# A change to a kernel

A Trainium2 kernel in Tile. Each change is traced through the code before it is run; then its result is given, and at the end why.

## The inputs

From the reference program:

~~~python
D_MODEL = 1024
BATCH = 1
SEQ = 1024
DEPTH = 1
D_MIX = 2 * D_MODEL
CONV_W = D_MIX // 4
CONV_K = 31
RET_W = D_MIX // 4
RET_HEADS = 4
RET_HD = RET_W // RET_HEADS
RET_CHUNK = 128
MLA_W = D_MIX // 2
MLA_HEADS = 8
MLA_V_HD = MLA_W // MLA_HEADS
MLA_NOPE = 128
MLA_ROPE = 64
MLA_Q_RANK = 384
MLA_KV_RANK = 256
ATTN_BLOCK = 128
ROPE_BASE = 10000.0
EPS = 1e-6
OFF_RET = 2 * CONV_W
OFF_QLAT = OFF_RET + 3 * RET_W
OFF_KVLAT = OFF_QLAT + MLA_Q_RANK
OFF_KROPE = OFF_KVLAT + MLA_KV_RANK
OFF_GATE = OFF_KROPE + MLA_ROPE
N_IN = OFF_GATE + D_MIX
SPLIT_POINTS = (OFF_RET, OFF_QLAT, OFF_KVLAT, OFF_KROPE, OFF_GATE)
kernel_name = "hybrid_conv_retention_mla_encoder"
_drawn_inputs = setup_inputs
def setup_inputs(seed: int = 0) -> dict:
    key = jax.random.key(seed)
    ks = jax.random.split(key, 16)
    f32 = jnp.float32
    nrm = lambda k, shape, s: jax.random.normal(k, shape, f32) * s
    base_logit = jnp.log(2.0 ** (5.0 + jnp.arange(RET_HEADS, dtype=f32)) - 1.0)
    return {
        "x": nrm(ks[0], (BATCH, SEQ, D_MODEL), 1.0),
        "norm_g": 1.0 + nrm(ks[1], (DEPTH, D_MODEL), 0.02),
        "w_in": nrm(ks[2], (DEPTH, D_MODEL, N_IN), D_MODEL ** -0.5),
        "conv_dw_w": nrm(ks[3], (DEPTH, CONV_K, CONV_W), CONV_K ** -0.5),
        "conv_dw_b": nrm(ks[4], (DEPTH, CONV_W), 0.02),
        "conv_ln_g": 1.0 + nrm(ks[5], (DEPTH, CONV_W), 0.02),
        "conv_ln_b": nrm(ks[6], (DEPTH, CONV_W), 0.02),
        "ret_decay_logit": base_logit[None, None, :] + nrm(ks[7], (DEPTH, 2, RET_HEADS), 0.1),
        "mla_qa_g": 1.0 + nrm(ks[8], (DEPTH, MLA_Q_RANK), 0.02),
        "mla_w_uq": nrm(ks[9], (DEPTH, MLA_Q_RANK, MLA_HEADS * (MLA_NOPE + MLA_ROPE)), MLA_Q_RANK ** -0.5),
        "mla_kva_g": 1.0 + nrm(ks[10], (DEPTH, MLA_KV_RANK), 0.02),
        "mla_w_ukv": nrm(ks[11], (DEPTH, MLA_KV_RANK, MLA_HEADS * (MLA_NOPE + MLA_V_HD)), MLA_KV_RANK ** -0.5),
        "w_out": nrm(ks[12], (DEPTH, D_MIX, D_MODEL), D_MIX ** -0.5),
        "final_g": 1.0 + nrm(ks[13], (D_MODEL,), 0.02),
    }
def setup_inputs(seed=0):
    import zlib
    import numpy as np
    out = dict(_drawn_inputs(seed))
    spreads = {}
    factors = {'norm_g': 4.117,
     'conv_dw_b': 8.0,
     'conv_ln_g': 8.0,
     'conv_ln_b': 8.0,
     'mla_qa_g': 8.0,
     'mla_kva_g': 8.0,
     'final_g': 2.739}
    for name, (base, spread) in spreads.items():
        noise = np.random.default_rng([zlib.crc32(name.encode()), seed]).standard_normal(out[name].shape)
        drawn = base * np.exp(spread * noise) if base else spread * noise
        out[name] = __import__('jax').numpy.asarray(drawn.astype(out[name].dtype))
    for name, factor in factors.items():
        out[name] = (out[name] * factor).astype(out[name].dtype)
    return out
~~~

## The kernel

This version passes the check below. Parts that the changes do not touch are left out, as marked.

~~~python
from contextlib import ExitStack
import numpy as np
import concourse.bass as bass
import concourse.tile as tile
from concourse import bass_isa, mybir
F32 = mybir.dt.float32
F32R = mybir.dt.float32r
AF = mybir.ActivationFunctionType
ALU = mybir.AluOpType
AX = mybir.AxisListType
ADD, SUB, MUL, MAX = ALU.add, ALU.subtract, ALU.mult, ALU.max
P = 128
S = 1024
D = 1024
KT = D // P
HS = 512
CONV_K = 31
HALO = CONV_K // 2
NC_CONV = 4
RH = 4
C = 128
NCH = S // C
MH = 8
QT = 3
KVT = 2
NG = 16
EPS = 1e-6
KSCALE = 128.0 ** -0.5
SM_SCALE = 192.0 ** -0.5
UW = 256
NU = 21
VH_BUFS = 10
K_BUFS, Q_BUFS = 4, 2
P_BUFS, PT_BUFS = 2, 3
NWA = 5
NYA = 5
LTB = 3
PRO = ["up", "pp", "pp", "pv", "S", "S", "up", "pp"]
MAIN2 = ["pp", "pp"]
BG2 = ["qk", "up", "qk", "up", "qk", "pv"]
T18, T19 = 8, 8
XN = [4, 1, 1, 1, 1, 1, 1, 1]
LASTC = [(0, 0, 256), (1, 0, HS), (0, 256, HS)]
SQD = (7,)
W2_BUFS = 11
NWARM = 12
POOL_SPLIT = range(4, 18)
V_G, V_CW, V_CB, V_LG, V_LB, V_QG, V_KG = 0, 8, 132, 136, 140, 144, 147
NV = 149
def body(tc, xT, x, w_in, w_uqn, w_uqr, w_uk, w_uv, w_out, vecs, decay, final_g,
         t_ret, t_mla, t_idx, t_iota, idm, out):
    nc = tc.nc
    act, dve, pool, pe, sp = nc.scalar, nc.vector, nc.gpsimd, nc.tensor, nc.sync
    def stt(eng, o, a, s, b, op0, op1):
        eng.scalar_tensor_tensor(o, a, s, b, op0=op0, op1=op1)
    def tt(eng, o, a, b, op):
        eng.tensor_tensor(o, a, b, op=op)
    def split_l(eng, lo, src, hi, scale=1.0):
        stt(eng, lo, src, scale, hi.bitcast(F32), MUL, SUB)
    root = ExitStack()
    const = root.enter_context(tc.tile_pool(name="const", bufs=1, side="left"))
    psx = ExitStack()
    psp = [psx.enter_context(tc.tile_pool(name="psum", bufs=1, space=bass.MemoryType.PSUM))]
    PSB = {"qk": 3, "pp": 2, "pv": 1, "up": 2}
    cnt = [0]
    def ps(tag, w=HS):
        cnt[0] += 1
        return psp[0].tile([P, w], F32, name=f"ps{cnt[0]}", tag=tag, bufs=PSB[tag])
    MAIN = ["qk", "pp", "qk", "pp", "qk"]
    BG = ["up", "up", "pv"]
    rr = {"m": 0, "b": 0}
    def ps_main():
        rr["m"] += 1
        return ps(MAIN[rr["m"] % len(MAIN)])
    def ps_bg():
        rr["b"] += 1
        return ps(BG[rr["b"] % len(BG)])
    def mk(pl, shape, dt=F32, tag=None, bufs=None):
        cnt[0] += 1
        kw = {} if bufs is None else {"bufs": bufs}
        return pl.tile(shape, dt, name=f"{tag}{cnt[0]}", tag=tag, **kw)
    r_dram = tc.dram_tile([S], F32, name="r_dram")
    g_dram = [tc.dram_tile([P, S], F32, name=f"g_dram{i}") for i in range(NG)]
    y_dram = [tc.dram_tile([P, S], F32, name=f"y_dram{i}") for i in range(NG)]
    l_dram = [tc.dram_tile([P, S], F32, name=f"l_dram{i}") for i in range(QT + KVT + 1)]
    vec = mk(const, [P, NV], tag="vec")
    rcol = mk(const, [P, KT], tag="rcol")
    eps_c = mk(const, [P, 8], tag="epsc")
    pool.memset(eps_c, -0.5)
    cwh = mk(const, [P, NC_CONV * CONV_K], tag="cwh")
    ones = mk(const, [P, P], tag="ones")
    pool.memset(ones, 1.0)
    def rsqrt_col(o, a, scale, eps):
        pool.tensor_scalar(o, a, scale, eps, op0=MUL, op1=ADD)
        n = o.shape[-1]
        pool.tensor_tensor(o, o, eps_c[:, :n], op=ALU.pow)
    p1x = ExitStack()
    p1 = p1x.enter_context(tc.tile_pool(name="p1", bufs=1, side="left"))
    xH = [mk(p1, [P, S], F32R, tag=f"xH{k}") for k in range(KT)]
    xL = [mk(p1, [P, S], F32R, tag=f"xL{k}") for k in range(KT)]
    rbc = mk(p1, [P, S], tag="rbc")
    r0x = ExitStack()
    r0 = r0x.enter_context(tc.tile_pool(name="r0", bufs=1, side="right"))
    cvx = ExitStack()
    cv = cvx.enter_context(tc.tile_pool(name="cv", bufs=1, side="right"))
    ssx = mk(cv, [P, S], tag="cm")
    def load_x(k, n):
        tf = mk(cv, [P, S + 2 * HALO], tag="hp", bufs=4)[:, :S]
        g = vec[:, V_G + k:V_G + k + 1]
        for i in range(n):
            c = slice(i * S // n, (i + 1) * S // n)
            sp.dma_start(tf[:, c], xT[k * P:(k + 1) * P, c])
            if k == 0 and i == 0:
                pool.dma_start(vec, vecs)
                w0[0][2](0, 1)
            act.activation(xH[k][:, c], tf[:, c], AF.Identity, scale=g)
            split_l(dve, xL[k][:, c], tf[:, c], xH[k][:, c], g)
        xraw.append(tf)
    def sq_x(k):
        tf = xraw[k]
        if k == 0:
            act.activation(ssx, tf, AF.Square)
        else:
            act.activation(tf, tf, AF.Square)
            tt(dve if k in SQD else pool, ssx, ssx, tf, ADD)
    xraw = []
    def load_w(u, g, steps=()):
        hi = mk(p1, [P, 4, UW], F32R, tag="wh", bufs=4)
        lo = mk(p1, [P, 4, UW], F32R, tag="wl", bufs=4)
        t = mk(p1, [P, 4, UW], tag="wraw", bufs=2)
        def piece(a, b):
            sp.dma_start(t[:, a:b], w_in[u, g, :, a:b])
            act.copy(hi[:, a:b], t[:, a:b])
            split_l(dve, lo[:, a:b], t[:, a:b], hi[:, a:b])
        if steps is None:
            return hi, lo, piece
        sp.dma_start(t, w_in[u, g])
        act.copy(hi, t)
        if u in POOL_SPLIT:
            tt(pool, lo, t, hi.bitcast(F32), SUB)
        else:
            split_l(dve, lo, t, hi)
        return hi, lo
    def load_unit(u):
        pr = [load_w(u, 0), load_w(u, 1)]
        return [(pr[k // 4][0][:, k % 4, :], pr[k // 4][1][:, k % 4, :]) for k in range(KT)]
    def mm3(o, sh, sl, mh, ml, first, last, skip=False):
        pe.matmul(o, sh, mh, start=first, stop=False, skip_group_check=skip)
        pe.matmul(o, sh, ml, start=False, stop=False, skip_group_check=skip)
        pe.matmul(o, sl, mh, start=False, stop=last, skip_group_check=skip)
    a_half = {}
    def ev_conv(ci, hp):
        def ev(t, h, o):
            hs = slice(h * HS, (h + 1) * HS)
            if t == 0:
                a = mk(cv, [P, HS], tag="ca", bufs=4)
                dve.tensor_tensor(a, o, rbc[:, hs], op=MUL)
                a_half[ci, h] = a
            else:
                b = mk(cv, [P, HS], tag="cb", bufs=2)
                dve.tensor_tensor(b, o, rbc[:, hs], op=MUL)
                act.activation(b, b, AF.Tanh, scale=0.5)
                stt(dve, hp[:, HALO + h * HS:HALO + (h + 1) * HS], b, 1.0, a_half[ci, h], ADD, MUL)
        return ev
    def ev_gate(gi):
        def ev(t, h, o):
            hs = slice(h * HS, (h + 1) * HS)
            a = mk(p1, [P, HS], tag="ga", bufs=2)
            dve.tensor_tensor(a, o, rbc[:, hs], op=MUL)
            act.activation(a, a, AF.Silu)
            sp.dma_start(g_dram[gi + t][:, hs], a)
        return ev
    gpool = [p1, "ga", 2]
    def ev_gate_t(gi):
        def ev(t, h, o):
            hs = slice(h * HS, (h + 1) * HS)
            a = mk(gpool[0], [P, HS], tag=gpool[1], bufs=gpool[2])
            gpool[:] = gpool[3:] + gpool[:3]
            stt(dve, a, o, 0.5, rbc[:, hs], MUL, MUL)
            act.activation(o, a, AF.Tanh)
            stt(dve, a, o, 1.0, a, ADD, MUL)
            sp.dma_start(g_dram[gi + t][:, hs], a)
        return ev
    bg = []
    def tick(n):
        while n > 0 and bg:
            g = bg.pop(0)
            try:
                next(g)
                n -= 1
                if g in rrobin:
                    bg.append(g)
                else:
                    bg.insert(0, g)
            except StopIteration:
                pass
    rrobin = []
    def drain():
        tick(1 << 30)
    def run_unit(u, w, ev, nxt, per, hook=None):
        res = None
        for t in range(2):
            for h in range(2):
                o = ps(first8.pop(0)) if first8 else ps_main()
                for k in range(KT):
                    if rrobin:
                        tick((k + 1) * per // KT - k * per // KT)
                    wh, wl = w[k]
                    mm3(o, wh[:, t * P:(t + 1) * P], wl[:, t * P:(t + 1) * P],
                        xH[k][:, h * HS:(h + 1) * HS], xL[k][:, h * HS:(h + 1) * HS],
                        k == 0, k == KT - 1)
                if t == 0 and h == 0 and nxt < NU:
                    res = load_unit(nxt)
                ev(t, h, o)
                if not rrobin:
                    tick(per)
                if hook is not None and t == 0 and h == 0:
                    hook()
        return res
# ... lines 220 to 224 left out
    for i in range(NWARM):
        pe.matmul(oz[:, :P], wz, wz, start=True, stop=True)
    w0 = []
    for k in range(KT):
        if k % 4 == 0:
            w0.append(load_w(0, k // 4, None))
        if k == 1:
            w0[0][2](1, 2)
        elif k > 0 and k % 2 == 0:
            w0[k // 4][2](k % 4, k % 4 + 2)
        load_x(k, XN[k])
        wh, wl = w0[k // 4][0][:, k % 4, :], w0[k // 4][1][:, k % 4, :]
        n = S // 4 if XN[k] == 4 else HS
        for h in range(2):
            for c in range(0, HS, n):
                for t in range(2):
                    c0 = h * HS + c
                    mm3(o4[2 * t + h][:, c:c + n], wh[:, t * P:(t + 1) * P], wl[:, t * P:(t + 1) * P],
                        xH[k][:, c0:c0 + n], xL[k][:, c0:c0 + n], k == 0 and c == 0, k == KT - 1, True)
        if k > 0:
            sq_x(k - 1)
    sq_x(KT - 1)
    dve.tensor_scalar(cwh, vec[:, V_CW:V_CB], 0.5, None, op0=MUL)
    wn = load_unit(1)
    hps, accs = [], []
    for i in range(NC_CONV):
        hp = mk(cv, [P, S + 2 * HALO], tag="hp", bufs=4)
        pool.memset(hp[:, :HALO], 0.0)
        pool.memset(hp[:, HALO + S:], 0.0)
        hps.append(hp)
        accs.append(mk(cv, [P, S], tag="acc", bufs=4))
    def row_rsqrt(ss, scale, eps, o, d):
        col = mk(const, [P, KT], tag="rrc", bufs=2)
        c = ps_bg()
        for n in range(KT):
            pe.matmul(c[:, n:n + 1], ss.rearrange("p (q n) -> p n q", n=KT)[:, n, :], ones[:, 0:1], start=True, stop=True)
        dve.tensor_scalar(col, c[:, :KT], scale, eps, op0=MUL, op1=ADD)
        pool.tensor_tensor(col, col, eps_c[:, :KT], op=ALU.pow)
        sp.dma_start(d.rearrange("(p n) -> p n", n=KT), col)
        if o is not None:
            sp.dma_start(o, d.rearrange("(o s) -> o s", o=1).to_broadcast([P, S]))
    row_rsqrt(ssx, 1.0 / D, EPS, rbc, r_dram)
    sp.dma_start(rcol, r_dram.rearrange("(t p) -> p t", p=P))
    dec = mk(const, [P, 8], tag="dec")
    sp.dma_start(dec, decay.to_broadcast([P, 8]))
    lg = mk(const, [P, 8], tag="lg")
    e1 = mk(const, [P, 8], tag="e1")
    e2 = mk(const, [P, 8], tag="e2")
    e3 = mk(const, [P, 8], tag="e3")
    act.activation(e1, dec, AF.Abs)
    act.activation(e1, e1, AF.Exp, scale=-1.0)
    dve.tensor_scalar(e2, e1, 2.0, None, op0=ADD)
    dve.reciprocal(e2, e2)
    dve.tensor_tensor(e1, e1, e2, op=MUL)
    dve.tensor_tensor(e2, e1, e1, op=MUL)
    NT = 9
    dve.memset(e3, 1.0 / (2 * NT + 1))
    for i in range(NT - 1, -1, -1):
        dve.tensor_tensor(e3, e3, e2, op=MUL)
        dve.tensor_scalar(e3, e3, 1.0 / (2 * i + 1), None, op0=ADD)
    dve.tensor_tensor(e3, e3, e1, op=MUL)
    dve.tensor_scalar(dec, dec, 0.0, None, op0=ALU.min)
    stt(dve, lg, e3, -2.0, dec, MUL, ADD)
    cr_dram = tc.dram_tile([S], F32, name="cr_dram")
    cm = mk(cv, [P, S], tag="cm")
    va = mk(cv, [P, S], tag="va")
    def conv_gen(ci):
        hp, acc = hps[ci], accs[ci]
        wv = cwh[:, ci * CONV_K:(ci + 1) * CONV_K]
        dve.tensor_scalar(acc, hp[:, 0:S], wv[:, 0:1], vec[:, V_CB + ci:V_CB + ci + 1], op0=MUL, op1=ADD)
        yield
        for j in range(1, CONV_K):
            stt(dve, acc, hp[:, j:j + S], wv[:, j:j + 1], acc, MUL, ADD)
            yield
        if ci > 0:
            tt(dve, cm, accs[0] if ci == 1 else cm, acc, ADD)
            yield
# ... lines 302 to 337 left out
        wn = run_unit(u, wn, ev_conv(u, hps[u]), u + 1, 3)
# ... lines 339 to 341 left out
        wn = run_unit(u, wn, ev_gate(2 * (u - 4)), u + 1, 4)
    i2 = mk(const, [P, P], tag="i2")
    sp.dma_start(i2, idm[1])
    lss = mk(cv, [P, S], tag="lss")
    lsk = mk(cv, [P, S], tag="lsk")
    def ev_lat(i0):
        def ev(t, h, o):
            i = i0 + t
            hs = slice(h * HS, (h + 1) * HS)
            a = mk(cv, [P, HS], tag="ca", bufs=4)
            tt(dve, a, o, rbc[:, hs], MUL)
            sp.dma_start(l_dram[i][:, hs], a)
            if i < 5:
                dst = lss if i < QT else lsk
                if i in (0, QT):
                    act.activation(dst[:, hs], a, AF.Square)
                else:
                    sq = mk(cv, [P, HS], tag="cb", bufs=2)
                    act.activation(sq, a, AF.Square)
                    tt(pool, dst[:, hs], dst[:, hs], sq, ADD)
        return ev
    for u in range(8, 11):
        wn = run_unit(u, wn, ev_lat(2 * (u - 8)), u + 1, 4)
    lq_dram = tc.dram_tile([S], F32, name="lq_dram")
    lk_dram = tc.dram_tile([S], F32, name="lk_dram")
    for ss, n, d in ((lss, 384.0, lq_dram), (lsk, 256.0, lk_dram)):
        row_rsqrt(ss, 1.0 / n, EPS, None, d)
    def trig(pl, tag):
        c, s_ = mk(pl, [P, S], tag=tag, bufs=2), mk(pl, [P, S], tag=tag, bufs=2)
        sp.dma_start(c, t_ret[0])
        sp.dma_start(s_, t_ret[1])
        tt(pool, c, c, rbc, MUL)
        tt(pool, s_, s_, rbc, MUL)
        return c, s_
    def ev_rope(dst, tr, tmp):
        cosr, sinr = tr
        def ev(t, h, o):
            hs = slice(h * HS, (h + 1) * HS)
            a, b = tmp()
            dve.tensor_tensor(a, o, cosr[:, hs], op=MUL)
            dve.tensor_tensor(b[0:64], o[64:128], sinr[64:128, hs], op=MUL)
            dve.tensor_tensor(b[64:128], o[0:64], sinr[0:64, hs], op=MUL)
            tt(pool, dst[:, t, hs], a, b, ADD)
        return ev
    def run_v(u, w, nxt, vN, per):
        res = None
        for sp2 in range(4):
            o = ps_main()
            for j in range(2):
                st = 2 * sp2 + j
                for k in range(KT):
                    kk_ = j * KT + k
                    if rrobin:
                        tick((kk_ + 1) * per // 16 - kk_ * per // 16)
                    mm3(o[:, j * UW:(j + 1) * UW], xH[k][:, st * P:(st + 1) * P], xL[k][:, st * P:(st + 1) * P],
                        w[k][0], w[k][1], k == 0, k == KT - 1)
            if sp2 == 0 and nxt < NU:
                res = load_unit(nxt)
            for j in range(2):
                st = 2 * sp2 + j
                act.activation(vN[:, st, :], o[:, j * UW:(j + 1) * UW], AF.Identity, scale=rcol[:, st:st + 1])
            if not rrobin:
                tick(per)
        return res
    kT, qT, vN = [None, None], [None, None], [None, None]
    kT[0], qT[0] = mk(r0, [P, 2, S], tag="k0"), mk(r0, [P, 2, S], tag="q0")
    vN[0] = mk(r0, [P, NCH, UW], tag="v0")
    tr0 = trig(cv, "xn")
    tmp0 = lambda: (mk(cv, [P, HS], tag="ca", bufs=4), mk(cv, [P, HS], tag="ca", bufs=4))
    wn = run_unit(11, wn, ev_rope(kT[0], tr0, tmp0), 12, 4)
    wn = run_unit(12, wn, ev_rope(qT[0], tr0, tmp0), 13, 4)
    wn = run_v(13, wn, 14, vN[0], 4)
    wn = run_unit(14, wn, ev_gate_t(8), 15, 6)
    drain()
    cvx.close()
    rtx = ExitStack()
    rt = rtx.enter_context(tc.tile_pool(name="rt", bufs=1, reuse_waits="tile", side="right"))
    kT[1], qT[1] = mk(rt, [P, 2, S], tag="k1"), mk(rt, [P, 2, S], tag="q1")
    vN[1] = mk(rt, [P, NCH, UW], tag="v1")
    tr1 = trig(rt, "b4")
    ident = mk(const, [P, P], tag="ident")
    sp.dma_start(ident, idm[0])
    def w2():
        return mk(rt, [P, HS], tag="w2", bufs=W2_BUFS)
    big = {"n": 0, "tile": None, "t": 0}
    def w2r(h):
        if h < 2:
            return mk(rt, [P, HS], F32R, tag="w2", bufs=W2_BUFS)
        i = big["n"] % 4
        big["n"] += 1
        if i == 0:
            big["t"] = (big["t"] + 1) % 3
            big["tile"] = mk(r0, [P, 2, S], F32R, tag=("v0", "k0", "q0")[big["t"]])
        return big["tile"][:, i // 2, i % 2 * HS:(i % 2 + 1) * HS]
# ... lines 436 to 443 left out
    act.activation(gC, lg, AF.Exp, scale=float(C))
# ... lines 445 to 460 left out
        for hf in range(2):
# ... lines 462 to 495 left out
        for hf in range(2):
# ... lines 497 to 551 left out
    wn = run_unit(15, wn, ev_rope(kT[1], tr1, tmp1), 16, 5)
    wn = run_unit(16, wn, ev_rope(qT[1], tr1, tmp1), 17, 5)
    wn = run_v(17, wn, 18, vN[1], 5)
    rrobin += [ret_gen(2), ret_gen(3)]
    bg += rrobin[1:]
    wn = run_unit(18, wn, ev_gate_t(10), 19, T18)
    wn = run_unit(19, wn, ev_gate_t(12), 20, T19)
    def hook():
        drain()
        rtx.close()
        r0x.close()
        fin = root.enter_context(tc.tile_pool(name="fin", bufs=1, reuse_waits="tile", side="right"))
        la = latx.enter_context(tc.tile_pool(name="la", bufs=1, reuse_waits="tile", side="right"))
        wt = wtx.enter_context(tc.tile_pool(name="wt", bufs=1, reuse_waits="tile", side="right"))
        late.extend([fin, la, wt])
        lx = lxx.enter_context(tc.tile_pool(name="lx", bufs=1, reuse_waits="tile", side="right"))
        late.append(lx)
        gpool[:] = [wt, "xr", 1, wt, "xs", 1]
    late, latx, wtx, lxx = [], ExitStack(), ExitStack(), ExitStack()
    wn = run_unit(20, wn, ev_gate_t(14), 21, 14, hook)
    fin, la, wt, lx = late
    lH = [mk(la, [P, S], F32R, tag=f"lH{i}") for i in range(5)]
    lL = [mk(la, [P, S], F32R, tag=f"lL{i}") for i in range(5)]
    def wload(src, n, w, tag):
        r = mk(wt, [P, HS], tag="wr", bufs=2)[:, :n * w].rearrange("p (n w) -> p n w", n=n)
        hi = mk(wt, [P, n, w], F32R, tag="wh" + tag)
        lo = mk(wt, [P, n, w], F32R, tag="wl" + tag)
        sp.dma_start(r, src)
        act.copy(hi, r)
        split_l(dve, lo, r, hi)
        return hi, lo
    def lw_k(h):
        return wload(w_uk[h], KVT, P, "k")
    def lw_q(h):
        return wload(w_uqn[h], QT, P, "q")
    def lw_r(p):
        return wload(w_uqr[p], QT, P, "r")
    def lw_v(p):
        return wload(w_uv[p], KVT, 256, "v")
    W = {("k", 0): lw_k(0), ("v", 0): lw_v(0)}
    W["r", 0] = lw_r(0)
    W["q", 0] = lw_q(0)
    def half(i):
        return slice(i * HS, (i + 1) * HS)
    def row_bc(pl, tag, d, h):
        t = mk(pl, [P, HS], tag=tag)
        sp.dma_start(t, d[half(h)].rearrange("(o s) -> o s", o=1).to_broadcast([P, HS]))
        return t
    krt, rows = [], {}
    def lat_rows(h):
        rows[1, h] = row_bc(fin, "rb", lk_dram, h)
        rows[0, h] = row_bc(wt, "xh", lq_dram, h)
    def lat(i, h):
        pl, tag, n = LT.pop(0)
        LT.append((pl, tag, n))
        t = mk(pl, [P, HS], tag=tag, bufs=n)
        sp.dma_start(t, l_dram[i][:, half(h)])
        g = vec[:, V_QG + i:V_QG + i + 1]
        tt(dve, t, t, rows[int(i >= QT), h], MUL)
        act.activation(lH[i][:, half(h)], t, AF.Identity, scale=g)
        split_l(dve, lL[i][:, half(h)], t, lH[i][:, half(h)], g)
    LT = [(lx, "lt", LTB)] * LTB + [(fin, "osb", 2), (fin, "g", 2)] * 2
    lat_rows(0)
    for i in range(QT + KVT):
        lat(i, 0)
    for h in range(2):
        t, tk = mk(lx, [P, HS], tag="kr", bufs=2), mk(fin, [P, HS], tag="g" if h else "osb", bufs=2)
        sp.dma_start(t, l_dram[5][:, half(h)])
        sp.dma_start(tk, t_mla[2][:, half(h)])
        tt(pool, t, t, tk, MUL)
        krt.append(t)
    p1x.close()
    psx.close()
    psp[0] = root.enter_context(tc.tile_pool(name="psa", bufs=1, space=bass.MemoryType.PSUM, reuse_waits="tile"))
# ... lines 626 to 628 left out
    at = atx.enter_context(tc.tile_pool(name="at", bufs=1, reuse_waits="tile", side="left"))
# ... lines 630 to 632 left out
    PRO_ = list(PRO)
    def sc(tag, bufs, dt=F32):
        return mk(at, [P, HS], dt, tag=tag, bufs=bufs)
    def g_kr():
        for h in range(2):
            o = ps_up()
            pe.matmul(o, i2, krt[h], start=True, stop=True)
            act.copy(K2[0:64, half(h)], o[0:64])
            act.copy(K3[64:128, half(h)], o[64:128])
            split_l(dve, K2[64:128, half(h)], o[64:128], K3[64:128, half(h)])
            split_l(dve, K3[0:64, half(h)], o[0:64], K2[0:64, half(h)])
    def ps_up():
        tag = PRO_.pop(0) if PRO_ else "up"
        return ps(tag, 2 * HS)[:, :HS] if tag == "S" else ps(tag)
    def up3(w, lat, n, hf):
        o = ps_up()
        for k in range(n):
            mm3(o, w[0][:, k, :], w[1][:, k, :], lH[lat + k][:, half(hf)], lL[lat + k][:, half(hf)], k == 0, k == n - 1)
        return o
    def g_k(h, hf):
        o = up3(W["k", h], QT, KVT, hf)
        hi, lo = sc("kH", K_BUFS, F32R), sc("kL", K_BUFS, F32R)
        act.copy(hi, o)
        split_l(dve, lo, o, hi)
        kk[h, hf] = hi, lo
    def g_q(h, hf):
        o = up3(W["q", h], 0, QT, hf)
        hi, lo = sc("qH", Q_BUFS, F32R), sc("qL", Q_BUFS, F32R)
        act.activation(hi, o, AF.Identity, scale=SM_SCALE)
        split_l(dve, lo, o, hi, SM_SCALE)
        qq[h, hf] = hi, lo
    rst = {}
    def g_r(p, hf):
        o = up3(W["r", p], 0, QT, hf)
        xr = mk(wt, [P, HS], tag="xr")
        xs = mk(wt, [P, HS], tag="xs")
        cs = [mk(wt, [P, HS], tag=g) for g in ("cosm", "sinm")]
        for i in range(2):
            sp.dma_start(cs[i], t_mla[i][:, half(hf)])
        act.copy(xr, o)
        for q in range(4):
            s0 = (q ^ 1) * 32
            sp.dma_start(xs[q * 32:(q + 1) * 32], xr[s0:s0 + 32])
        rst[p, hf] = xr, xs, cs
    def g_r2(p, hf):
        xr, xs, cs = rst.pop((p, hf))
        tt(pool, xr, xr, cs[0], MUL)
        tt(pool, xs, xs, cs[1], MUL)
        tt(pool, xr, xr, xs, ADD)
        xh = mk(wt, [P, HS], F32R, tag="xh")
        act.copy(xh, xr)
        a, b = sc("QA", 2, F32R), sc("QB", 3, F32R)
        split_l(dve, a[0:64], xr[0:64], xh[0:64])
        split_l(dve, b[0:64], xr[64:128], xh[64:128])
        act.copy(a[64:128], xh[0:64].bitcast(F32))
        act.copy(b[64:128], xh[64:128].bitcast(F32))
        q2[2 * p, hf], q2[2 * p + 1, hf] = a, b
    def g_v(p, i):
        wh, wl = W["v", p]
        o = ps_up()
        for j in range(2):
            st = 2 * i + j
            for k in range(KVT):
                ss = slice(st * P, (st + 1) * P)
                mm3(o[:, j * 256:(j + 1) * 256], lH[QT + k][:, ss], lL[QT + k][:, ss], wh[:, k, :], wl[:, k, :],
                    k == 0, k == KVT - 1)
        for j in range(2):
            kt = 2 * i + j
            oj = o[:, j * 256:(j + 1) * 256]
            hi = mk(at, [P, 256], F32R, tag="vH", bufs=VH_BUFS)
            lo = mk(at, [P, 256], F32R, tag="vL", bufs=VH_BUFS)
            act.copy(hi, oj)
            split_l(dve, lo, oj, hi)
            vv[p, kt] = hi, lo
    class Unit:
        def __init__(self, u):
            self.h, self.qh = u // 2, u % 2
            self.rs = mk(at, [P, 4], tag="rs", bufs=2)
            self.p = []
            self.PT = [None, None]
        def qk(self, i):
            t, j = i // 2, i % 2
            if j == 0:
                self.S = ps("S", 2 * HS)
            kh, kl = kk[self.h, j]
            qh, ql = qq[self.h, self.qh]
            Q2 = q2[self.h, self.qh]
            ts = slice(t * P, (t + 1) * P)
            o = self.S[:, half(j)]
            pe.matmul(o, qh[:, ts], kh, start=True, stop=False)
            pe.matmul(o, qh[:, ts], kl, start=False, stop=False)
            pe.matmul(o, ql[:, ts], kh, start=False, stop=False)
            pe.matmul(o, Q2[:, ts], K2[:, half(j)], start=False, stop=False)
            pe.matmul(o, Q2[:, ts], K3[:, half(j)], start=False, stop=True)
            if j == 1:
                nm = mk(at, [P, 1], tag="nm", bufs=4)
                dve.tensor_reduce(nm, self.S, axis=AX.X, op=MAX, negate=True)
                p = mk(at, [P, S], tag="P", bufs=P_BUFS)
                act.activation(p, self.S, AF.Exp, bias=nm, accum_out=self.rs[:, t:t + 1])
                self.p.append(p)
        def tr(self, t, j):
            if t == 0:
                self.PT[j] = [mk(at, [P, 4, HS], F32R, tag=g, bufs=PT_BUFS) for g in ("PH", "PL")]
            ph, pl = (v[:, :, t * P:(t + 1) * P] for v in self.PT[j])
            o = ps("pp")
            for c in range(4):
                pe.transpose(o[:, c * P:(c + 1) * P], self.p[t][:, (4 * j + c) * P:(4 * j + c + 1) * P], ident)
            o = o.rearrange("p (c q) -> p c q", c=4)
            act.copy(ph, o)
            split_l(dve, pl, o, ph)
        def norm(self):
            i = self.h * 2 + self.qh
            self.g = mk(fin, [P, HS], tag="g", bufs=2)
            sp.dma_start(self.g, g_dram[8 + self.h][:, half(self.qh)])
            dve.reciprocal(self.rs, self.rs)
            d = tc.dram_tile([HS], F32, name=f"rs_dram{i}")
            sp.dma_start(d.rearrange("(t p) -> p t", p=P), self.rs)
            rb = mk(fin, [P, HS], tag="rb", bufs=1)
            sp.dma_start(rb, d.rearrange("(o s) -> o s", o=1).to_broadcast([P, HS]))
            tt(pool, self.g, self.g, rb, MUL)
        def pvs(self, q):
            if q == 0:
                self.pv = ps("pv")
            p, c = self.h // 2, (self.h % 2) * P
            ph, pl = self.PT[q // 2]
            for i in range(2 * q, 2 * q + 2):
                vh, vl = vv[p, i]
                mm3(self.pv, vh[:, c:c + P], vl[:, c:c + P], ph[:, i % 4], pl[:, i % 4], i == 0, i == 7)
        def fin(self):
            o = mk(fin, [P, HS], tag="osb", bufs=2)
            tt(dve, o, self.pv, self.g, MUL)
            sp.dma_start(y_dram[8 + self.h][:, half(self.qh)], o)
    tail = ExitStack()
    tail.enter_context(tc.manual_schedule(engines={mybir.EngineType.PE}))
    lat_rows(1)
    g_r(0, 0)
    g_k(0, 0)
    g_v(0, 0)
    g_v(0, 1)
    lat(3, 1)
    lat(4, 1)
    g_r2(0, 0)
    g_kr()
    g_q(0, 0)
    g_k(0, 1)
    for i in range(QT):
        lat(i, 1)
    lxx.close()
    def ld(kind, i, f):
        return lambda: W.update({(kind, i): f(i)})
    def slot_plan(u):
        p, r = u // 4, u % 4
        a, b = 2 * p, 2 * p + 1
        last = p == MH // 2 - 1
        if r == 0:
            d = {0: [lambda: g_q(a, 1)], 1: [lambda: g_k(b, 0)], 2: [ld("q", b, lw_q)],
                 6: [lambda: g_v(p, 1)], 7: [lambda: g_v(p, 2)]}
            if not last:
                d[3] = [ld("r", p + 1, lw_r)]
            if p == 0:
                d[0].insert(0, ld("k", b, lw_k))
                d[1].insert(0, lambda: g_r(0, 1))
                d[3] = [lambda: g_r2(0, 1)] + d[3]
                d[6] = [lambda: g_v(0, 2)]
                d[7] = [lambda: g_v(0, 3)]
            return d
        if r == 1:
            d = {0: [lambda: g_v(p, 3)], 1: [lambda: g_q(b, 0)], 6: [lambda: g_k(b, 1)]}
            if p == 0:
                del d[0]
            if not last:
                d[2] = [ld("v", p + 1, lw_v)]
                d[7] = [lambda: g_r(p + 1, 0)]
            return d
        if r == 2:
            d = {0: [lambda: g_q(b, 1)]}
            if not last:
                d[0].append(ld("k", a + 2, lw_k))
                d[1] = [lambda: g_r2(p + 1, 0)]
                d[2] = [ld("q", a + 2, lw_q)]
                d[6] = [lambda: g_k(a + 2, 0)]
                d[7] = [lambda: g_k(a + 2, 1)]
            return d
        if last:
            return {}
        return {0: [ld("k", b + 2, lw_k), lambda: g_r(p + 1, 1)], 1: [lambda: g_q(a + 2, 0)],
                3: [lambda: g_r2(p + 1, 1)], 6: [lambda: g_v(p + 1, 0)]}
    fg_y = {}
    NUN = 2 * MH
    def wo_mm(st, k, c, a=0, b=HS):
        yh, yl = fg_y[st // 4, k]
        ss = slice((st % 4) * P, (st % 4 + 1) * P)
        cs = slice(c * HS + a, c * HS + b)
        mm3(ob[st % 4][c][:, a:b], yh[:, ss], yl[:, ss], woH[k][:, cs], woL[k][:, cs], k == 0, k == NG - 1, st == 7)
    prev = None
    for u in range(NUN):
        cur = Unit(u)
        plan = slot_plan(u)
        if u == NUN - 2:
            for f in plan.pop(0):
                f()
            wtx.close()
            latx.close()
            pax = ExitStack()
            pa = pax.enter_context(tc.tile_pool(name="pa", bufs=1, reuse_waits="tile", side="right"))
            woH = [mk(pa, [P, D], F32R, tag=f"woH{k}") for k in range(NWA)]
            woL = [mk(pa, [P, D], F32R, tag=f"woL{k}") for k in range(NWA)]
            rp = [pa, 1, 1]
            def wo_load(k):
                t = mk(rp[0], [P, D], tag="wor", bufs=rp[1])
                sp.dma_start(t, w_out[k * P:(k + 1) * P, :])
                act.copy(woH[k], t)
                split_l(dve, woL[k], t, woH[k])
            def y_load(hf, k):
                if rp[0] is not pa and k % 2:
                    t = mk(fin, [P, HS], tag="g", bufs=2)
                else:
                    t = mk(rp[0], [P, HS], tag="yr", bufs=rp[2])
                pool_ = pa if k % 8 < NYA else rp[0]
                hi = mk(pool_, [P, HS], F32R, tag=f"yh{k % 8}")
                lo = mk(pool_, [P, HS], F32R, tag=f"yl{k % 8}")
                sp.dma_start(t, y_dram[k][:, half(hf)])
                act.copy(hi, t)
                split_l(dve, lo, t, hi)
                fg_y[hf, k] = hi, lo
            plan = {3 + k: [lambda k=k: wo_load(k), lambda k=k: y_load(0, k)] for k in range(NWA)}
        if u == NUN - 1:
            ob = [None, None, None, [None, ps("up")]]
            plan = {i: [lambda k=k: wo_mm(3, k, 1)] for k, i in enumerate((0, 1, 6, 7, 7))}
            plan[7].append(lambda: wo_mm(3, 3, 1))
        for i in range(8):
            cur.qk(i)
            q = (i - 3) % 8
            if i >= 3:
                cur.tr(q // 2, q % 2)
            elif prev:
                prev.tr(q // 2, q % 2)
            if prev and i == 0:
                prev.norm()
            if prev and 2 <= i < 6:
                prev.pvs(i - 2)
            if prev and i == 5:
                prev.fin()
            for f in plan.get(i, []):
                f()
        prev = cur
    SB = [("S",), ("S",), ("pp", "pp"), ("pv", "up")]
    def bank_pair(i):
        if i < 2:
            o = ps("S", 2 * HS)
            return [o[:, half(c)] for c in range(2)]
        return [ps(a) for a in SB[i]]
    prev.norm()
    prev.tr(2, 1)
    ob[0] = bank_pair(0)
    for k in range(NWA):
        for c in range(2):
            wo_mm(0, k, c)
    prev.tr(3, 0)
    prev.tr(3, 1)
    ob[1] = bank_pair(1)
    for k in range(NWA):
        for c in range(2):
            wo_mm(1, k, c)
    for q in range(4):
        prev.pvs(q)
    prev.fin()
    atx.close()
    pb = root.enter_context(tc.tile_pool(name="pb", bufs=1, reuse_waits="tile", side="left"))
    rp[:] = [pb, 2, 2]
    woH += [mk(pb, [P, D], F32R, tag=f"woH{k}") for k in range(NWA, NG)]
    woL += [mk(pb, [P, D], F32R, tag=f"woL{k}") for k in range(NWA, NG)]
    fg = mk(pb, [P, D], tag="fg")
    for k in range(NWA, 8):
        wo_load(k)
        y_load(0, k)
    ob[2] = bank_pair(2)
    for k in range(NWA):
        for c in range(2):
            wo_mm(2, k, c)
    ob[3][0] = ps("pv")
    for k in range(NWA):
        wo_mm(3, k, 0)
    for k in range(NWA, 8):
        for st in range(4):
            for c in range(2):
# ... lines 919 to 972 left out
def _tables():
    f = np.float32
    pos = np.arange(S, dtype=f)
    def cs(dim):
        inv = (f(1.0) / (f(10000.0) ** (np.arange(0, dim, 2, dtype=f) / f(dim)))).astype(f)
        ang = (pos[:, None] * inv[None, :]).astype(f)
        ang = np.concatenate([ang, ang], axis=-1)
        return np.cos(ang).astype(f), np.sin(ang).astype(f)
# ... lines 981 to 985 left out
    ss = s * sg
# ... lines 987 to 995 left out
    e2 = np.tile(np.eye(64, dtype=f), (2, 2))
    idm = np.stack([eye, e2])
# ... lines 998 to 1015 left out
    def pt(v):
        return np.ascontiguousarray(v.reshape(-1, 128).T)
    def kp(v, w):
        return v.reshape(-1, P, v.shape[1] // w, w).transpose(2, 1, 0, 3)
# ... lines 1020 to 1025 left out
    t_ret, t_mla, t_idx, t_iota, idm = _tables()
    res = dict(
        xT=x.T, x=x, w_in=a["w_in"][0][:, _cols()].reshape(2, 4, P, NU, UW).transpose(3, 0, 2, 1, 4),
        w_uqn=kp(uq[:, :, :128].reshape(384, 1024), P), w_uqr=kp(uq[:, :, 128:].reshape(384, 512), P),
        w_uk=kp(ukv[:, :, :128].reshape(256, 1024), P), w_uv=kp(ukv[:, :, 128:].reshape(256, 1024), 256),
# ... lines 1031 to 1034 left out
def kernel(**inputs):
# ... lines 1036 to 1040 left out
    for name, v in arrays.items():
        feeds[f"in_{name}_dram"] = v
        args[name] = nc.dram_tensor(f"in_{name}_dram", v.shape, mybir.dt.from_np(v.dtype), kind="ExternalInput").ap()
    o = nc.dram_tensor("out_0_dram", (S, D), F32, kind="ExternalOutput").ap()
# ... lines 1045 to 1049 left out
~~~

## The check

Each version is built for the chip and then run in the instruction-level simulator with its race detector on. The run must end, and the outputs must be finite and agree with the reference within bounds. A version can fail by a data race, a semaphore race, a deadlock, NaN or inf, wrong values, a read of memory that it has not written, or a refusal by the build. The simulator fills memory that was never written with NaN and refuses most reads of bytes that still belong to an earlier tile. Tile gives a tile its slot at its first write; tiles of one tag take their slots in the order in which the code first writes them, while other ready work may be reordered; a deadlock over slots is found when the kernel is built.

## Change 1, to the kernel above

~~~diff
--- before.py
+++ after.py
@@ -41,10 +41,9 @@
 T18, T19 = 8, 8
 XN = [4, 1, 1, 1, 1, 1, 1, 1]
 LASTC = [(0, 0, 256), (1, 0, HS), (0, 256, HS)]
-SQD = (7,)
 W2_BUFS = 11
 NWARM = 12
-POOL_SPLIT = range(4, 18)
+MAN = {mybir.EngineType.Activation, mybir.EngineType.DVE}
 V_G, V_CW, V_CB, V_LG, V_LB, V_QG, V_KG = 0, 8, 132, 136, 140, 144, 147
 NV = 149
 def body(tc, xT, x, w_in, w_uqn, w_uqr, w_uk, w_uv, w_out, vecs, decay, final_g,
@@ -105,7 +104,7 @@
     cv = cvx.enter_context(tc.tile_pool(name="cv", bufs=1, side="right"))
     ssx = mk(cv, [P, S], tag="cm")
     def load_x(k, n):
-        tf = mk(cv, [P, S + 2 * HALO], tag="hp", bufs=4)[:, :S]
+        tf = mk(cv, [P, S + 2 * HALO], tag="hp", bufs=4)[:, :S] if k < 4 else mk(cv, [P, S], tag="acc", bufs=4)
         g = vec[:, V_G + k:V_G + k + 1]
         for i in range(n):
             c = slice(i * S // n, (i + 1) * S // n)
@@ -122,7 +121,7 @@
             act.activation(ssx, tf, AF.Square)
         else:
             act.activation(tf, tf, AF.Square)
-            tt(dve if k in SQD else pool, ssx, ssx, tf, ADD)
+            tt(dve, ssx, ssx, tf, ADD)
     xraw = []
     def load_w(u, g, steps=()):
         hi = mk(p1, [P, 4, UW], F32R, tag="wh", bufs=4)
@@ -136,10 +135,7 @@
             return hi, lo, piece
         sp.dma_start(t, w_in[u, g])
         act.copy(hi, t)
-        if u in POOL_SPLIT:
-            tt(pool, lo, t, hi.bitcast(F32), SUB)
-        else:
-            split_l(dve, lo, t, hi)
+        split_l(dve, lo, t, hi)
         return hi, lo
     def load_unit(u):
         pr = [load_w(u, 0), load_w(u, 1)]
@@ -241,9 +237,8 @@
                     c0 = h * HS + c
                     mm3(o4[2 * t + h][:, c:c + n], wh[:, t * P:(t + 1) * P], wl[:, t * P:(t + 1) * P],
                         xH[k][:, c0:c0 + n], xL[k][:, c0:c0 + n], k == 0 and c == 0, k == KT - 1, True)
-        if k > 0:
-            sq_x(k - 1)
-    sq_x(KT - 1)
+    for k in range(KT):
+        sq_x(k)
     dve.tensor_scalar(cwh, vec[:, V_CW:V_CB], 0.5, None, op0=MUL)
     wn = load_unit(1)
     hps, accs = [], []
@@ -253,18 +248,23 @@
         pool.memset(hp[:, HALO + S:], 0.0)
         hps.append(hp)
         accs.append(mk(cv, [P, S], tag="acc", bufs=4))
-    def row_rsqrt(ss, scale, eps, o, d):
-        col = mk(const, [P, KT], tag="rrc", bufs=2)
+    def row_rsqrt(ss, scale, eps, o, d, col=None):
+        if col is None:
+            col = mk(const, [P, KT], tag="rrc", bufs=2)
         c = ps_bg()
         for n in range(KT):
-            pe.matmul(c[:, n:n + 1], ss.rearrange("p (q n) -> p n q", n=KT)[:, n, :], ones[:, 0:1], start=True, stop=True)
+            pe.matmul(c[:, n:n + 1], ss[:, n * P:(n + 1) * P], ones[:, 0:1], start=True, stop=True)
         dve.tensor_scalar(col, c[:, :KT], scale, eps, op0=MUL, op1=ADD)
         pool.tensor_tensor(col, col, eps_c[:, :KT], op=ALU.pow)
-        sp.dma_start(d.rearrange("(p n) -> p n", n=KT), col)
+        pe.transpose(c[:KT, P:2 * P], col, ident)
+        row = mk(cv, [P, HS], tag="cb", bufs=2)[:KT, :P]
+        act.copy(row, c[:KT, P:2 * P])
+        sp.dma_start(d.rearrange("(n p) -> n p", p=P), row)
         if o is not None:
             sp.dma_start(o, d.rearrange("(o s) -> o s", o=1).to_broadcast([P, S]))
-    row_rsqrt(ssx, 1.0 / D, EPS, rbc, r_dram)
-    sp.dma_start(rcol, r_dram.rearrange("(t p) -> p t", p=P))
+    ident = mk(const, [P, P], tag="ident")
+    sp.dma_start(ident, idm[0])
+    row_rsqrt(ssx, 1.0 / D, EPS, rbc, r_dram, rcol)
     dec = mk(const, [P, 8], tag="dec")
     sp.dma_start(dec, decay.to_broadcast([P, 8]))
     lg = mk(const, [P, 8], tag="lg")
@@ -361,7 +361,7 @@
                     tt(pool, dst[:, hs], dst[:, hs], sq, ADD)
         return ev
     for u in range(8, 11):
-        wn = run_unit(u, wn, ev_lat(2 * (u - 8)), u + 1, 4)
+        wn = run_unit(u, wn, ev_lat(2 * (u - 8)), u + 1, 2)
     lq_dram = tc.dram_tile([S], F32, name="lq_dram")
     lk_dram = tc.dram_tile([S], F32, name="lk_dram")
     for ss, n, d in ((lss, 384.0, lq_dram), (lsk, 256.0, lk_dram)):
@@ -408,9 +408,9 @@
     vN[0] = mk(r0, [P, NCH, UW], tag="v0")
     tr0 = trig(cv, "xn")
     tmp0 = lambda: (mk(cv, [P, HS], tag="ca", bufs=4), mk(cv, [P, HS], tag="ca", bufs=4))
-    wn = run_unit(11, wn, ev_rope(kT[0], tr0, tmp0), 12, 4)
-    wn = run_unit(12, wn, ev_rope(qT[0], tr0, tmp0), 13, 4)
-    wn = run_v(13, wn, 14, vN[0], 4)
+    wn = run_unit(11, wn, ev_rope(kT[0], tr0, tmp0), 12, 3)
+    wn = run_unit(12, wn, ev_rope(qT[0], tr0, tmp0), 13, 3)
+    wn = run_v(13, wn, 14, vN[0], 3)
     wn = run_unit(14, wn, ev_gate_t(8), 15, 6)
     drain()
     cvx.close()
@@ -419,8 +419,6 @@
     kT[1], qT[1] = mk(rt, [P, 2, S], tag="k1"), mk(rt, [P, 2, S], tag="q1")
     vN[1] = mk(rt, [P, NCH, UW], tag="v1")
     tr1 = trig(rt, "b4")
-    ident = mk(const, [P, P], tag="ident")
-    sp.dma_start(ident, idm[0])
     def w2():
         return mk(rt, [P, HS], tag="w2", bufs=W2_BUFS)
     big = {"n": 0, "tile": None, "t": 0}
@@ -572,25 +570,24 @@
     fin, la, wt, lx = late
     lH = [mk(la, [P, S], F32R, tag=f"lH{i}") for i in range(5)]
     lL = [mk(la, [P, S], F32R, tag=f"lL{i}") for i in range(5)]
-    def wload(src, n, w, tag):
+    WSRC = {"k": (w_uk, KVT, P), "q": (w_uqn, QT, P), "r": (w_uqr, QT, P), "v": (w_uv, KVT, 256)}
+    W, WR = {}, {}
+    def w_dma(tag, i):
+        src, n, w = WSRC[tag]
         r = mk(wt, [P, HS], tag="wr", bufs=2)[:, :n * w].rearrange("p (n w) -> p n w", n=n)
+        sp.dma_start(r, src[i])
+        WR[tag, i] = r
+    def w_cv(tag, i):
+        src, n, w = WSRC[tag]
+        r = WR.pop((tag, i))
         hi = mk(wt, [P, n, w], F32R, tag="wh" + tag)
         lo = mk(wt, [P, n, w], F32R, tag="wl" + tag)
-        sp.dma_start(r, src)
         act.copy(hi, r)
         split_l(dve, lo, r, hi)
-        return hi, lo
-    def lw_k(h):
-        return wload(w_uk[h], KVT, P, "k")
-    def lw_q(h):
-        return wload(w_uqn[h], QT, P, "q")
-    def lw_r(p):
-        return wload(w_uqr[p], QT, P, "r")
-    def lw_v(p):
-        return wload(w_uv[p], KVT, 256, "v")
-    W = {("k", 0): lw_k(0), ("v", 0): lw_v(0)}
-    W["r", 0] = lw_r(0)
-    W["q", 0] = lw_q(0)
+        W[tag, i] = hi, lo
+    for t_ in "kvrq":
+        w_dma(t_, 0)
+        w_cv(t_, 0)
     def half(i):
         return slice(i * HS, (i + 1) * HS)
     def row_bc(pl, tag, d, h):
@@ -600,7 +597,12 @@
     krt, rows = [], {}
     def lat_rows(h):
         rows[1, h] = row_bc(fin, "rb", lk_dram, h)
-        rows[0, h] = row_bc(wt, "xh", lq_dram, h)
+        if h:
+            t = sc("QB", 3)
+            sp.dma_start(t, lq_dram[half(1)].rearrange("(o s) -> o s", o=1).to_broadcast([P, HS]))
+            rows[0, 1] = t
+        else:
+            rows[0, 0] = row_bc(wt, "xh", lq_dram, 0)
     def lat(i, h):
         pl, tag, n = LT.pop(0)
         LT.append((pl, tag, n))
@@ -727,9 +729,11 @@
             if j == 1:
                 nm = mk(at, [P, 1], tag="nm", bufs=4)
                 dve.tensor_reduce(nm, self.S, axis=AX.X, op=MAX, negate=True)
-                p = mk(at, [P, S], tag="P", bufs=P_BUFS)
-                act.activation(p, self.S, AF.Exp, bias=nm, accum_out=self.rs[:, t:t + 1])
-                self.p.append(p)
+                self.nm = nm
+        def ex(self, t):
+            p = mk(at, [P, S], tag="P", bufs=P_BUFS)
+            act.activation(p, self.S, AF.Exp, bias=self.nm, accum_out=self.rs[:, t:t + 1])
+            self.p.append(p)
         def tr(self, t, j):
             if t == 0:
                 self.PT[j] = [mk(at, [P, 4, HS], F32R, tag=g, bufs=PT_BUFS) for g in ("PH", "PL")]
@@ -740,15 +744,19 @@
             o = o.rearrange("p (c q) -> p c q", c=4)
             act.copy(ph, o)
             split_l(dve, pl, o, ph)
-        def norm(self):
-            i = self.h * 2 + self.qh
+        def rec(self):
             self.g = mk(fin, [P, HS], tag="g", bufs=2)
             sp.dma_start(self.g, g_dram[8 + self.h][:, half(self.qh)])
             dve.reciprocal(self.rs, self.rs)
-            d = tc.dram_tile([HS], F32, name=f"rs_dram{i}")
-            sp.dma_start(d.rearrange("(t p) -> p t", p=P), self.rs)
+        def norm(self):
+            d = tc.dram_tile([HS], F32, name=f"rs_dram{self.h * 2 + self.qh}")
+            c = ps("pp")
+            pe.transpose(c[:4, :P], self.rs, ident)
+            row = mk(at, [4, P], tag="rr", bufs=1)
+            act.copy(row, c[:4, :P])
+            pool.dma_start(d.rearrange("(t p) -> t p", p=P), row)
             rb = mk(fin, [P, HS], tag="rb", bufs=1)
-            sp.dma_start(rb, d.rearrange("(o s) -> o s", o=1).to_broadcast([P, HS]))
+            pool.dma_start(rb, d.rearrange("(o s) -> o s", o=1).to_broadcast([P, HS]))
             tt(pool, self.g, self.g, rb, MUL)
         def pvs(self, q):
             if q == 0:
@@ -764,59 +772,56 @@
             sp.dma_start(y_dram[8 + self.h][:, half(self.qh)], o)
     tail = ExitStack()
     tail.enter_context(tc.manual_schedule(engines={mybir.EngineType.PE}))
+    inner = ExitStack()
+    if MAN:
+        inner.enter_context(tc.manual_schedule(engines=MAN))
+    g_kr()
+    w_dma("k", 1)
     lat_rows(1)
-    g_r(0, 0)
     g_k(0, 0)
     g_v(0, 0)
+    lat(3, 1)
     g_v(0, 1)
-    lat(3, 1)
     lat(4, 1)
-    g_r2(0, 0)
-    g_kr()
+    g_r(0, 0)
     g_q(0, 0)
     g_k(0, 1)
+    w_cv("k", 1)
+    w_dma("q", 1)
+    g_r2(0, 0)
     for i in range(QT):
         lat(i, 1)
     lxx.close()
-    def ld(kind, i, f):
-        return lambda: W.update({(kind, i): f(i)})
     def slot_plan(u):
         p, r = u // 4, u % 4
         a, b = 2 * p, 2 * p + 1
-        last = p == MH // 2 - 1
+        more = p < MH // 2 - 1
+        D_ = lambda t, i: [lambda: w_dma(t, i)]
+        C_ = lambda t, i: [lambda: w_cv(t, i)]
         if r == 0:
-            d = {0: [lambda: g_q(a, 1)], 1: [lambda: g_k(b, 0)], 2: [ld("q", b, lw_q)],
-                 6: [lambda: g_v(p, 1)], 7: [lambda: g_v(p, 2)]}
-            if not last:
-                d[3] = [ld("r", p + 1, lw_r)]
             if p == 0:
-                d[0].insert(0, ld("k", b, lw_k))
-                d[1].insert(0, lambda: g_r(0, 1))
-                d[3] = [lambda: g_r2(0, 1)] + d[3]
-                d[6] = [lambda: g_v(0, 2)]
-                d[7] = [lambda: g_v(0, 3)]
+                d = {0: [lambda: g_q(a, 1)], 1: [lambda: g_r(0, 1)], 2: [lambda: g_v(0, 2)], 3: [lambda: g_v(0, 3)],
+                     4: [lambda: g_k(b, 0)] + C_("q", b), 6: [lambda: g_r2(0, 1)]}
+            else:
+                d = {0: [lambda: g_q(a, 1)], 1: [lambda: g_k(b, 0)], 4: C_("q", b), 6: [lambda: g_v(p, 1)],
+                     7: [lambda: g_v(p, 2)]}
+            if more:
+                d[5] = D_("r", p + 1)
             return d
         if r == 1:
-            d = {0: [lambda: g_v(p, 3)], 1: [lambda: g_q(b, 0)], 6: [lambda: g_k(b, 1)]}
-            if p == 0:
-                del d[0]
-            if not last:
-                d[2] = [ld("v", p + 1, lw_v)]
-                d[7] = [lambda: g_r(p + 1, 0)]
+            d = {1: [lambda: g_q(b, 0)], 6: [lambda: g_k(b, 1)]}
+            if p:
+                d[0] = [lambda: g_v(p, 3)]
+            if more:
+                d.update({2: C_("r", p + 1), 3: D_("v", p + 1), 5: D_("k", a + 2), 7: [lambda: g_r(p + 1, 0)]})
             return d
+        if not more:
+            return {0: [lambda: g_q(b, 1)]} if r == 2 else {}
         if r == 2:
-            d = {0: [lambda: g_q(b, 1)]}
-            if not last:
-                d[0].append(ld("k", a + 2, lw_k))
-                d[1] = [lambda: g_r2(p + 1, 0)]
-                d[2] = [ld("q", a + 2, lw_q)]
-                d[6] = [lambda: g_k(a + 2, 0)]
-                d[7] = [lambda: g_k(a + 2, 1)]
-            return d
-        if last:
-            return {}
-        return {0: [ld("k", b + 2, lw_k), lambda: g_r(p + 1, 1)], 1: [lambda: g_q(a + 2, 0)],
-                3: [lambda: g_r2(p + 1, 1)], 6: [lambda: g_v(p + 1, 0)]}
+            return {0: [lambda: g_q(b, 1)], 2: C_("v", p + 1), 3: D_("q", a + 2), 4: C_("k", a + 2), 5: D_("k", b + 2),
+                    6: C_("q", a + 2) + [lambda: g_r2(p + 1, 0), lambda: g_k(a + 2, 0)], 7: [lambda: g_k(a + 2, 1)]}
+        return {0: [lambda: g_r(p + 1, 1)], 1: [lambda: g_q(a + 2, 0)], 2: C_("k", b + 2), 3: D_("q", b + 2),
+                6: [lambda: g_r2(p + 1, 1), lambda: g_v(p + 1, 0)]}
     fg_y = {}
     NUN = 2 * MH
     def wo_mm(st, k, c, a=0, b=HS):
@@ -838,37 +843,58 @@
             woH = [mk(pa, [P, D], F32R, tag=f"woH{k}") for k in range(NWA)]
             woL = [mk(pa, [P, D], F32R, tag=f"woL{k}") for k in range(NWA)]
             rp = [pa, 1, 1]
-            def wo_load(k):
+            def wo_dma(k):
                 t = mk(rp[0], [P, D], tag="wor", bufs=rp[1])
                 sp.dma_start(t, w_out[k * P:(k + 1) * P, :])
+                return t
+            def wo_cv(k, t):
                 act.copy(woH[k], t)
                 split_l(dve, woL[k], t, woH[k])
-            def y_load(hf, k):
+            def y_dma(hf, k):
                 if rp[0] is not pa and k % 2:
                     t = mk(fin, [P, HS], tag="g", bufs=2)
                 else:
                     t = mk(rp[0], [P, HS], tag="yr", bufs=rp[2])
+                sp.dma_start(t, y_dram[k][:, half(hf)])
+                return t
+            def y_cv(hf, k, t):
                 pool_ = pa if k % 8 < NYA else rp[0]
                 hi = mk(pool_, [P, HS], F32R, tag=f"yh{k % 8}")
                 lo = mk(pool_, [P, HS], F32R, tag=f"yl{k % 8}")
-                sp.dma_start(t, y_dram[k][:, half(hf)])
                 act.copy(hi, t)
                 split_l(dve, lo, t, hi)
                 fg_y[hf, k] = hi, lo
-            plan = {3 + k: [lambda k=k: wo_load(k), lambda k=k: y_load(0, k)] for k in range(NWA)}
+            def wo_load(k):
+                wo_cv(k, wo_dma(k))
+            def y_load(hf, k):
+                y_cv(hf, k, y_dma(hf, k))
+            raw = {}
+            def dma_k(k):
+                raw[k] = wo_dma(k), y_dma(0, k)
+            def cv_k(k):
+                w_, y_ = raw.pop(k)
+                wo_cv(k, w_)
+                y_cv(0, k, y_)
+            plan = {1: [lambda: dma_k(0)]}
+            for k in range(NWA):
+                plan[3 + k] = [lambda k=k: cv_k(k)] + ([lambda k=k: dma_k(k + 1)] if k < NWA - 1 else [])
         if u == NUN - 1:
             ob = [None, None, None, [None, ps("up")]]
             plan = {i: [lambda k=k: wo_mm(3, k, 1)] for k, i in enumerate((0, 1, 6, 7, 7))}
             plan[7].append(lambda: wo_mm(3, 3, 1))
         for i in range(8):
             cur.qk(i)
+            if prev and i == 0:
+                prev.rec()
+            if prev and i == 1:
+                prev.norm()
             q = (i - 3) % 8
             if i >= 3:
                 cur.tr(q // 2, q % 2)
             elif prev:
                 prev.tr(q // 2, q % 2)
-            if prev and i == 0:
-                prev.norm()
+            if i % 2:
+                cur.ex(i // 2)
             if prev and 2 <= i < 6:
                 prev.pvs(i - 2)
             if prev and i == 5:
@@ -882,8 +908,9 @@
             o = ps("S", 2 * HS)
             return [o[:, half(c)] for c in range(2)]
         return [ps(a) for a in SB[i]]
+    prev.rec()
+    prev.tr(2, 1)
     prev.norm()
-    prev.tr(2, 1)
     ob[0] = bank_pair(0)
     for k in range(NWA):
         for c in range(2):
@@ -897,6 +924,7 @@
     for q in range(4):
         prev.pvs(q)
     prev.fin()
+    inner.close()
     atx.close()
     pb = root.enter_context(tc.tile_pool(name="pb", bufs=1, reuse_waits="tile", side="left"))
     rp[:] = [pb, 2, 2]
~~~

### Trace

1. The diff in order.
 - Constants: `SQD` and `POOL_SPLIT` go, `MAN` comes.
 - `load_x`: k≥4 lands in tag `acc` instead of `hp`. `sq_x` adds on DVE and runs after the loop.
 - `load_w`: the low split is always on DVE.
 - `row_rsqrt`: contiguous column blocks, a PE transpose into `c[:KT, P:2*P]`, a `cb` row, a new pattern for the DRAM write, and `rcol` as `col`. `ident` moves earlier.
 - Tick counts become smaller for units 8 to 13.
 - Weight loading is split into `w_dma` and `w_cv`.
 - `lat_rows(1)` uses tag `QB`.
 - `Unit`: exp is split off as `ex`, and `norm` becomes `rec` plus `norm` with a transpose and tile `rr`.
 - ACT and DVE are placed under the manual schedule; the prologue and slot plan are reordered; `w_out` and y loads are split.

2. `load_x`: do the raw tiles survive until the late `sq_x`? Tiles k=0..3 fill the four `hp` slots and k=4..7 the four `acc` slots, so no raw tile reuses another. The padded `hps` and the `accs` come after all squares in code. `ssx` is written at k=0 and accumulated at k=1..7 on DVE. Nothing overwrites a live tile.

3. `row_rsqrt` layout. Block n gives `c[p, n]` = the sum for position 128n+p. `rcol[:, st]` is used for positions st·128+p, the same map. The transpose gives `[8,128]`, row n holding position 128n+p, and `"(n p) -> n p"` stores it in order. `c[:, :KT]` is read by DVE before `col` exists, and the transpose needs `col`, so clearing bank bits harms no open sum. `ident` is loaded before the call. Pool touches only SBUF; ACT evacuates PSUM. `mk(cv, ..."cb")` is legal because `cvx.close()` comes after unit 14. The later calls on `lss` and `lsk` pass `col=None` and get `rrc`. Values agree.

4. Smaller ticks: `drain()` still runs before `cvx.close()`. The `xn` tag is used by `trig`; whether the conv tail also uses it sits in the omitted conv_post lines, so that stays unjudged.

5. Weights: is each `W` entry ready, and are slots free in code order now that ACT and DVE keep that order? `wr` has 2 slots. Sequence: k1 dma, k1 cv, q1 dma, u0 i4 q1 cv, i5 r1 dma, u1 i2 r1 cv, i3 v1 dma, i5 k2 dma, u2 i2 v1 cv, i3 q2 dma, i4 k2 cv, i5 k3 dma, i6 q2 cv, u3 i2 k3 cv, i3 q3 dma, u4 i4 q3 cv. Never more than two are live. For the single-slot `wh*` tags: k1 cv follows `g_k(0, 1)`; q1 cv follows `g_q(0,1)` at u0 i0; r1 cv follows `g_r(0,1)` at u0 i1; v1 cv follows `g_v(0,3)` at u0 i3; k2 cv follows `g_k(1,1)` at u1 i6; q2 cv follows `g_q(1,1)` at u2 i0. For the last pair, q7 is fetched at u11 and converted at u12 i4, before `g_q(7,0)` at u13 i1. `g_q(7,1)` runs by `plan.pop(0)` at u14 before `wtx.close()`.

6. Produced operands. `kH` has 4 slots: `g_k(2,0)` at u2 i6 takes that of (0,0), last read in u1; (3,0) at u4 i1 takes that of (1,0), last read in u3. `qH` has 2: (1,0) at u1 i1 follows unit 0, (2,1) at u4 i0 follows unit 3. `vH` has 10: `g_v(1,1)` at u4 i6 takes slots last read by unit 3's `pvs`, which end at u4 i5. `xr`, `xs`, `cosm`, `sinm` alternate: g_r u1 i7, g_r2 u2 i6, g_r u3 i0, g_r2 u3 i6.

7. `QB` with 3 slots: row tile in 0, b(0,0) in 1, b(0,1) in 2, b(1,0) at u2 i6 in 0, b(1,1) at u3 i6 in 1. Could the row block one of these? Its last reader is `lat(2, 1)`, before unit 0; b(0,0) was last read in unit 2. `sc` is defined before `lat_rows(1)`, and the h=0 call does not touch it.

8. Prologue banks: eight `PRO` entries serve g_kr (up, pp), g_k pp, g_v pv, g_v S, g_r S, g_q up, g_k pp. Each reused bank has its ACT and DVE readers earlier. `g_v(0, 1)` reads columns 256..511 of half 0; `g_k(0, 1)` comes after `lat(3,1)` and `lat(4,1)`. `LT` hands out osb, g, lt, lt, lt, each with earlier readers finished in code.

9. Exp split: can `ex` read the wrong `S` or `nm`? `ex(i // 2)` follows `qk(i)` at odd i, and the next `S` is created at i+1. `P` has 2 slots: p2 at i5 follows tr(0,1) at i4; p3 at i7 follows tr(1,1) at i6; the next unit's p0 at i1 follows tr(2,1) at i0; its p1 at i3 follows tr(3,1) at i2. tr(0,0) at i3 reads p0 from i1. No cycle.

10. `norm`: `rec` at i0 follows `ex(3)` of the previous unit. The transpose at i1 takes a `pp` bank whose earlier readers are behind it, and ACT copies it out before the row DMA. `d[128t+p] = rs[p,t]`, unchanged. Both DMAs and the multiply are tracked through `d`, `rb` and `g`, with Tile placing the waits between the two DMAs. `prev.fin()` at i5 is later. At the tail, `rec`, `tr(2,1)`, `norm` keep this order.

11. Unit 14: dma 0 at i1; at i3 cv 0 then dma 1; i7 cv 4. Single `wor` and `yr` slots are freed before each reload. Unit 15 uses k=0..4 afterwards.

12. Space: is `rr` too much? `at`: 8192+49152+16384+8192+4096+6144+20480+8192+192+512 = 121536, with K2/K3 assumed there at 4096 each. Right side: fin 10240, la 40960, wt 26624, lx 10240 = 88064. Visible const is about 2432. The total is 212032 against about 208 KiB. Growth is 512 bytes; hidden const tiles decide the remaining 960, so a small risk stays.

13. Nested manual schedules open tail then inner and close inner first; the printed lines show no conflict. The riskiest new accesses are the `QB` row, closed by its `lat(i, 1)` readers preceding unit 0, and the `P` slots under fixed engine order, closed by tr(0,1) at i4 preceding `ex(2)` at i5. Left over are the 512-byte growth and the unseen conv tags. The forecast is a pass.

Verdict before the run: it passes the check (chance of passing: 82 in 100).

### Result

The version passed the check.

## Why change 1 passed

A near version deadlocked:

~~~text
DeadlockException: Deadlock detected!
Tile g777_5150 (needed by I-5151, InstDMACopy from kernel.py::744) is waiting for a slot of tag 'g' of pool 'fin' (bufs=2); all of that tag's slots are held by g680_4711, g726_4926.
Tile wr701_4808 (needed by I-4809, InstDMACopy from kernel.py::578) is waiting for a slot of tag 'wr' of pool 'wt' (bufs=2); all of that tag's slots are held by wr622_4470, wr669_4662.
Tile cosm722_4910 (needed by I-4912, InstDMACopy from kernel.py::668) is waiting for a slot of tag 'cosm' of pool 'wt' (bufs=1); all of that tag's slots are held by cosm639_4541.
[cut]
~~~

From that version to this one:

~~~diff
--- before.py
+++ after.py
@@ -598,5 +598,10 @@
     def lat_rows(h):
         rows[1, h] = row_bc(fin, "rb", lk_dram, h)
-        rows[0, h] = row_bc(wt, "xh", lq_dram, h)
+        if h:
+            t = sc("QB", 3)
+            sp.dma_start(t, lq_dram[half(1)].rearrange("(o s) -> o s", o=1).to_broadcast([P, HS]))
+            rows[0, 1] = t
+        else:
+            rows[0, 0] = row_bc(wt, "xh", lq_dram, 0)
     def lat(i, h):
         pl, tag, n = LT.pop(0)
~~~

The easiest break was the half-1 `lq_dram` row. Its readers, `lat(i, 1)` for i = 0 to 2, come after `g_r2(0, 0)` in code. `g_r2` takes tag `xh` of `wt`, which has one slot, and under `MAN` ACT and DVE keep code order.

The near version put the row in `xh`. `act.copy(xh, xr)` on ACT then waits for a slot that is freed only by the `lat(i, 1)` reads on DVE, and those stand in DVE's order behind the `split_l` calls of `g_r2(0, 0)`, which need that copy. The version here writes `t = sc("QB", 3)`. The row and `b` of `g_r2(0, 0)` hold two of three slots, and `xh` is free because the `rows[0, 0]` readers came earlier.

The message shows the downstream stall. By counting names, cosm639 likely belongs to `g_r(0, 1)`, wr622 and wr669 to the q1 and r1 loads, and g680 and g726 to `rec` of units 0 and 1. All need ACT or DVE work after `g_r2(0, 0)`. The k1 load, converted before it, is not among the holders. The printed part names no `xh`, so that link rests on the code and on the one-hunk difference. The rule, a slot freed only after its last reader plus fixed engine order, comes from the code and the checker's slot rule.

On a chip. No chip run of this version is shown, and a pass in the simulator leaves that open.

The trace in hindsight. Step 7 decided it, in part. It places the row in `QB` slot 0 and ends it at `lat(2, 1)`, but never says that `g_r2(0, 0)` stands between the row's write and those reads, nor that `xh` would cycle.

Step 12 is false: "Visible const is about 2432". The printed tiles give 608 + 32 + 32 + 512 + 512 + 64 + 160 + 512 + 512 = 2944. So "The total is 212032" should be 212544, and "the remaining 960" should be about 290. The pass settles that space sufficed.

Step 4 left the conv tail to hidden lines, step 12 assumed K2/K3 sizes, and step 13 took the nested schedules on trust. The pass settles these for the checker only.

To carry over. When ACT and DVE are put under manual order, check for each single-slot tag that every reader of the old tile stands in code before the next first write. Include temporary rows that borrow a tag, such as `xh` here.
